# A change to a kernel

A Trainium2 kernel in Tile. Each change is traced through the code before it is run; then its result is given, and at the end why.

## The inputs

From the reference program:

~~~python
D_MODEL = 2048
BATCH = 1
SEQ = 256
DEPTH = 1
MIX_WIDTH = D_MODEL
GROUP_WIDTH = MIX_WIDTH // 4
RET_HEADS = 4
RET_DK = GROUP_WIDTH // (2 * RET_HEADS)
RET_DV = 2 * RET_DK
RET_CHUNK = 128
SSD_INNER = GROUP_WIDTH
SSD_HEADDIM = 64
SSD_HEADS = SSD_INNER // SSD_HEADDIM
SSD_GROUPS = 2
SSD_STATE = 128
SSD_CONV = 4
SSD_CHUNK = 128
SSD_CONV_DIM = SSD_INNER + 2 * SSD_GROUPS * SSD_STATE
DT_MIN = 1e-3
DT_MAX = 1e-1
DIFF_HEADS = 4
DIFF_HD = GROUP_WIDTH // (2 * DIFF_HEADS)
DIFF_QBLOCK = 128
DIL_HEADS = 8
DIL_HD = GROUP_WIDTH // DIL_HEADS
DIL_PATTERNS = ((128, 1), (512, 4), (2048, 16))
FFN_HIDDEN = -(-8 * D_MODEL // (3 * 256)) * 256
IN_COLS = sum(IN_SPLITS)
NORM_EPS = 1e-6
kernel_name = 'hybrid_parallel_head_group_block'
_first_inputs = setup_inputs
_narrow_inputs = setup_inputs
~~~

The reference program's inputs, by name, type and shape:

~~~text
x: float32 [1, 256, 2048]
norm_mix_pre: float32 [1, 2048]
w_in: float32 [1, 2048, 6152]
ret_norm: float32 [1, 512]
ssd_conv_w: float32 [1, 1024, 4]
ssd_conv_b: float32 [1, 1024]
ssd_dt_bias: float32 [1, 8]
ssd_a_log: float32 [1, 8]
ssd_d: float32 [1, 8]
ssd_norm: float32 [1, 512]
diff_lambda: float32 [1, 4, 64]
diff_norm: float32 [1, 128]
w_out: float32 [1, 2048, 2048]
norm_mix_post: float32 [1, 2048]
norm_ffn_pre: float32 [1, 2048]
w_gate: float32 [1, 2048, 5632]
w_up: float32 [1, 2048, 5632]
w_down: float32 [1, 5632, 2048]
norm_ffn_post: float32 [1, 2048]
~~~

## The kernel

This version passes the check below. Parts that the changes do not touch are left out, as marked.

~~~python
from contextlib import ExitStack
import numpy as np
import concourse.bass as bass
import concourse.tile as tile
from concourse import mybir
from concourse.masks import make_identity
from concourse._compat import with_exitstack
F32 = mybir.dt.float32
F32R = mybir.dt.float32r
AF = mybir.ActivationFunctionType
ALU = mybir.AluOpType
AX = mybir.AxisListType
P = 128
S = 256
D = 2048
KT = D // P
FF = 5632
EPS = 1e-6
NEG = -1e30
LAM_INIT = 0.2
W_IN_BLOCKS = [
    ("lv", 5640, 512), ("lq", 4616, 512), ("lk", 5128, 512),
    ("dq", 3080, 512), ("dk", 3592, 512), ("dv", 4104, 512),
    ("sx0", 2048, 384), ("sx1", 2432, 384), ("sx2", 2816, 264), ("sz", 1536, 512),
    ("rqk", 0, 512), ("rv", 512, 512), ("rg", 1024, 512),
]
WARM = 9
CK = 2
FFB = FF // 512
FKT = FF // P
S_UNITS = (0, 2, 4)
S_DOWN = ((0, 1, 5, 8), (0, 1, 3, 5, 7, 8, 10))
X_STEPS = [(0, 1), (1, 2), (2, 4), (4, 6), (6, 8), (8, 10), (10, 12), (12, 14), (14, 16)]
def _pieces(cols, n_kt):
    off, out = 0, []
    for n in cols:
        row = []
        for c in range(n_kt // CK):
            row.append((off, n))
            off += P * CK * n
        out.append(row)
    return out, off
def _pack(w, blocks, n_kt):
    parts = []
    for c0, n in blocks:
        b = w[:, c0:c0 + n].reshape(n_kt // CK, CK, P, n).transpose(0, 2, 1, 3)
        parts.append(np.ascontiguousarray(b).reshape(-1))
    return np.concatenate(parts)
def _pack4(wa, wb, blocks, n_kt):
    parts = []
    for (ca, cb, n) in blocks:
        a, b = (w[:, c:c + n].reshape(n_kt // 2, 2, P, n) for w, c in ((wa, ca), (wb, cb)))
        q = np.stack([a[:, 0], b[:, 1], b[:, 0], a[:, 1]], axis=2)
        parts.append(np.ascontiguousarray(q).reshape(-1))
    return np.concatenate(parts)
def _consts():
    p = np.arange(P, dtype=np.float64)
    h4 = np.arange(4, dtype=np.float64)
    gam = np.log1p(-np.exp2(-5.0 - h4))
    rel = np.arange(S, dtype=np.float64)[None, :] - p[:, None]
    ret = np.where(rel[:, None, :] >= 0, np.exp(gam[None, :, None] * np.maximum(rel, 0)[:, None, :]), 0.0) / 8.0
    dist = p[:, None] - np.arange(S, dtype=np.float64)[None, :] + P
    ok = dist >= 0
    s4 = np.exp2(-8.0 * (h4 + 1.0) / 4)
    dif = np.where(ok[:, None, :], -8.0 * s4[None, :, None] * dist[:, None, :], NEG)
    s8 = np.exp2(-8.0 * (np.arange(8, dtype=np.float64) + 1.0) / 8)
    cnt = ((dist <= 128).astype(np.float64) + (dist % 4 == 0) + (dist % 16 == 0)) * ok
    logc = np.where(cnt > 0, np.log(np.maximum(cnt, 1.0)), 0.0)
    dil = np.where((cnt > 0)[:, None, :], 8.0 * (logc[:, None, :] - s8[None, :, None] * dist[:, None, :]), NEG)
    tri = (p[:, None] <= p[None, :]).astype(np.float64)
    msk = np.concatenate([tri, np.ones((P, P)), tri, 1.0 - tri], axis=1)
    f = lambda a: np.ascontiguousarray(a.astype(np.float32).reshape(P, -1))
    return {"c_ret": f(ret), "c_dif": f(dif), "c_dil": f(dil), "c_msk": f(msk)}
@with_exitstack
def block_kernel(ctx: ExitStack, tc: tile.TileContext, I, out):
    nc = tc.nc
    big = ctx.enter_context(tc.tile_pool(name="big", bufs=34))
    wp = ctx.enter_context(tc.tile_pool(name="wp", bufs=4))
    t2p = ctx.enter_context(tc.tile_pool(name="t2p", bufs=4))
    cst = ctx.enter_context(tc.tile_pool(name="cst", bufs=1))
    sm = ctx.enter_context(tc.tile_pool(name="sm", bufs=2))
    ps_a = ctx.enter_context(tc.tile_pool(name="ps_a", bufs=4, space=bass.MemoryType.PSUM))
    ps_b = ctx.enter_context(tc.tile_pool(name="ps_b", bufs=2, space=bass.MemoryType.PSUM))
    ps_c = ctx.enter_context(tc.tile_pool(name="ps_c", bufs=2, space=bass.MemoryType.PSUM))
    dram = ctx.enter_context(tc.tile_pool(name="dram", bufs=1, space=bass.MemoryType.DRAM))
    count = {"b": 0, "t": 0}
    def T(shape, name, dt=F32):
        count["t"] += 1
        return big.tile(shape, dt, tag="t", name=f"{name}_{count['t']}")
    def T2(n, name):
        count["t"] += 1
        return t2p.tile([P, n], F32, tag="t2", name=f"{name}_{count['t']}")
    def mixps(name):
        count["b"] += 1
        pool = ps_b if count["b"] % 2 else ps_c
        return pool.tile([P, 512], F32, tag="b", name=f"{name}_{count['b']}")
    def accps(name):
        count["b"] += 1
        return ps_a.tile([P, 512], F32, tag="a", name=f"{name}_{count['b']}")
    ident = cst.tile([P, P], F32, name="ident")
    make_identity(nc, ident)
    mhalf = cst.tile([P, 8], F32, name="mhalf")
    nc.vector.memset(mhalf, -0.5)
    ones = cst.tile([P, P], F32, name="ones")
    nc.vector.memset(ones, 1.0)
    nc.scalar.activation(mhalf, mhalf, AF.Copy)
    wps = ps_c.tile([P, 512], F32, tag="b", name="warm_ps")
    for _ in range(WARM):
        nc.tensor.matmul(wps[:, :P], lhsT=ones, rhs=ones, start=True, stop=True)
    def late(ins):
        tc.keep_in_program_order(ins)
    def rsq(ss, n, k, name, rest=EPS):
        a = sm.tile([P, 8], F32, tag="rs_a", name=f"{name}_a")
        nc.gpsimd.tensor_scalar(a[:, :k], ss, 1.0 / n, rest, ALU.mult, ALU.add)
        r = cst.tile([P, 8], F32, name=f"{name}_r")
        nc.gpsimd.tensor_tensor(r[:, :k], a[:, :k], mhalf[:, :k], ALU.pow)
        return r
    def row_scale(ss, n, name):
        nc.vector.tensor_reduce(ss[:, 4:5], ss[:, 0:3], AX.X, ALU.add)
        nc.vector.tensor_scalar(ss[:, 4:5], ss[:, 4:5], 1.0 / n, EPS, ALU.mult, ALU.add)
        return rsq(ss[:, 3:4], n, 1, name, ss[:, 4:5])
    def bc(ap, n):
        return ap.unsqueeze(2).to_broadcast([ap.shape[0], ap.shape[1], n])
    def split_w(src, off, n, held=False, fine=False):
        raw = wp.tile([P, CK * 512], F32, tag="raw", bufs=5, name="raw")
        if held:
            hi, lo = (T([P, CK, 512], q, F32R) for q in ("hi", "lo"))
        else:
            hi, lo = (wp.tile([P, CK, 512], F32R, tag=q, name=q) for q in ("hi", "lo"))
        r3 = raw[:, :CK * n].rearrange("p (c n) -> p c n", c=CK)
        w3 = src[off:off + P * CK * n].rearrange("(p c n) -> p c n", p=P, c=CK)
        for k in [slice(k, k + 1) for k in range(CK)] if fine else [slice(0, CK)]:
            nc.sync.dma_start(r3[:, k, :], w3[:, k, :])
            nc.scalar.copy(hi[:, k, :n], r3[:, k, :])
            nc.vector.tensor_tensor(lo[:, k, :n], r3[:, k, :], hi[:, k, :n].bitcast(F32), ALU.subtract)
        return hi, lo
    def operand(name, n_kt):
        return [T([P, 2, 2, S], name, F32R) for _ in range(n_kt // 2)]
    def part(x, kt, i, cols=slice(0, S)):
        return x[kt // 2][:, kt % 2, i, cols]
    def mm3(acc, x, kt, half, ws, n, first, last):
        a, b = (part(x, kt, i, slice(half * P, (half + 1) * P)) for i in range(2))
        for d, (hi, lo) in zip(acc, ws):
            nc.tensor.matmul(d[:, :n], lhsT=a, rhs=hi[:, kt % CK, :n], start=first, stop=False)
            nc.tensor.matmul(d[:, :n], lhsT=a, rhs=lo[:, kt % CK, :n], start=False, stop=False)
        for d, (hi, lo) in zip(acc, ws):
            nc.tensor.matmul(d[:, :n], lhsT=b, rhs=hi[:, kt % CK, :n], start=False, stop=last)
    def gemm_T(x, src, row, n_kt, accs, group=1, between=None):
        for c0 in range(0, n_kt // CK, group):
            ws = []
            for c in range(c0, c0 + group):
                if between and c in between:
                    between[c]()
                ws.append(split_w(src, *row[c]))
            for j, d in enumerate(accs):
                cols = slice(j * P, (j + 1) * P)
                for k in range(group * CK):
                    kt = c0 * CK + k
                    hi, lo = ws[k // CK]
                    mms = [
                        (d, hi[:, k % CK, cols], x[kt // 2][:, kt % 2].rearrange("p a b -> p (a b)")),
                        (d[:, S:2 * S], lo[:, k % CK, cols], part(x, kt, 0)),
                    ]
                    if kt > 0:
                        mms.reverse()
                    for i, (o, l, r) in enumerate(mms):
                        nc.tensor.matmul(o, lhsT=l, rhs=r, start=kt == 0 and i == 0, stop=kt == n_kt - 1 and i == 1)
    def add_parts(dst, acc):
        nc.scalar.copy(dst, acc[:, :S])
        nc.vector.tensor_tensor(dst, dst, acc[:, S:2 * S], ALU.add)
    def gemm(x, srcs, rows, n, n_kt, accs, skew=0, held=(), between=None):
        n_c = n_kt // CK
        ws = {}
        def piece(c, half):
            if c not in ws:
                ws[c] = [split_w(src, *row[c], c in held) for src, row in zip(srcs, rows)]
            for k in range(CK):
                kt = c * CK + k
                mm3(accs[half], x, kt, half, ws[c], n, kt == 0, kt == n_kt - 1)
        for c in range(n_c + skew):
            if between and c in between:
                between[c]()
            if c < n_c:
                piece(c, 0)
            if c >= skew:
                piece(c - skew, 1)
    def split_T(ps, x, kt0, half):
        cols = slice(half * P, (half + 1) * P)
        for i in range(2):
            v = ps[:, i * 256:(i + 1) * 256].rearrange("p (a b) -> p a b", a=2)
            d1, d2 = (x[kt0 // 2 + i][:, :, q, cols] for q in range(2))
            nc.scalar.copy(d1, v)
            nc.vector.tensor_tensor(d2, v, d1.bitcast(F32), ALU.subtract)
    def spread(rs, name):
        ps = mixps(name)
        for h in range(2):
            d = t2p.tile([P, P], F32, tag="t2", name=f"{name}{h}")
            nc.vector.tensor_scalar(d, ident, rs[h][:, 0:1], None, ALU.mult)
            nc.tensor.matmul(ps[:, h * P:(h + 1) * P], lhsT=ones, rhs=d, start=True, stop=True)
        o = cst.tile([P, S], F32, tag="rs_bc", name=name)
        nc.vector.tensor_copy(o, ps[:, :S])
        return o
    def tr4(src, name, n=4):
        ps = mixps(name)
        for j in range(n):
            nc.tensor.transpose(ps[:, j * P:(j + 1) * P], src[:, j * P:(j + 1) * P], ident)
        return ps
    g_mix = cst.tile([P, KT], F32, name="g_mix")
    nc.scalar.dma_start(g_mix, I["g_mix"])
    xs = operand("xs", KT)
    def prep_x(k0, k1):
        n = k1 - k0
        raw = wp.tile([P, CK * 512], F32, tag="raw", bufs=5, name="rawx")
        nc.sync.dma_start(raw[:, :n * S], I["xT"][k0 * P * S:k1 * P * S].rearrange("(p f) -> p f", p=P))
        for k in range(n):
            kt = k0 + k
            v = raw[:, k * S:(k + 1) * S]
            a, b = part(xs, kt, 0), part(xs, kt, 1)
            nc.scalar.activation(a, v, AF.Copy, scale=g_mix[:, kt:kt + 1])
            nc.vector.scalar_tensor_tensor(b, v, g_mix[:, kt:kt + 1], a.bitcast(F32), ALU.mult, ALU.subtract)
    rs_x = []
    ss_x = [sm.tile([P, 3], F32, tag="ssx", name=f"ssx{h}") for h in range(2)]
    def x_stats(half, q):
        raw = wp.tile([P, CK * 512], F32, tag="raw", bufs=5, name="rawt")
        late(nc.sync.dma_start(raw, I["x"][half * P:(half + 1) * P, q * 1024:(q + 1) * 1024]))
        nc.scalar.activation(raw, raw, AF.Square, accum_out=ss_x[half][:, q:q + 1])
    def load_const(name, src, n):
        t = T([P, n], name)
        late(nc.sync.dma_start(t, src))
        return t
    w_rows, _ = _pieces([n for _, _, n in W_IN_BLOCKS], KT)
    col = {name: i for i, (name, _, _) in enumerate(W_IN_BLOCKS)}
    def project(name, between=None):
        i = col[name]
        n = W_IN_BLOCKS[i][2]
        accs = [[accps(f"{name}{h}")] for h in range(2)]
        gemm(xs, [I["w_in"]], [w_rows[i]], n, KT, accs, between=between)
        return [a[0] for a in accs], n
    def evict(name, func=None, between=None):
        accs, n = project(name, between)
        t = T([P, 2, n], name)
        for h in range(2):
            nc.scalar.activation(t[:, h, :], accs[h][:, :n], func or AF.Copy, scale=rs_x[h][:, 0:1])
        return t
    def project_T(name, out=None, between=None):
        i = col[name]
        nt = W_IN_BLOCKS[i][2] // P
        accs = [accps(f"{name}{j}") for j in range(nt)]
        gemm_T(xs, I["w_in"], w_rows[i], KT, accs, 2, between)
        if out is None:
            out = T([P, nt, S], name + "T")
        for j in range(nt):
            add_parts(out[:, j, :], accs[j])
            nc.vector.tensor_tensor(out[:, j, :], out[:, j, :], rs_bc[0], ALU.mult)
        return out
    ms = [None] * 4
    def mix_out(g, half, o):
        if ms[g] is None:
            ms[g] = operand("ms", 4)
        split_T(tr4(o, "mo"), ms[g], 0, half)
    def softmax_rows(sc, bias, h, stats, base, name):
        t = T2(384, name)
        mx, l = stats
        for i, (lo, hi, b0) in enumerate(((0, 256, 0), (256, 384, 128))):
            nc.vector.tensor_tensor_reduce(
                out=t[:, lo:hi], in0=sc[:, lo:hi], in1=bias[:, h * S + b0:(h + 1) * S], scale=1.0, scalar=-3.0e38,
                op0=ALU.add, op1=ALU.max, accum_out=mx[:, base + i:base + i + 1])
        nc.vector.tensor_scalar(mx[:, base:base + 2], mx[:, base:base + 2], -0.125, None, ALU.mult)
        for i, (lo, hi) in enumerate(((0, 256), (256, 384))):
            nc.scalar.activation(t[:, lo:hi], t[:, lo:hi], AF.Exp, bias=mx[:, base + i:base + i + 1], scale=0.125,
                                 accum_out=l[:, base + i:base + i + 1])
        return t
    def scores(qT, kT, j, name):
        ps = [mixps(f"{name}{i}") for i in range(2)]
        for o, q, k in ((slice(0, 256), slice(128, 256), slice(0, 256)), (slice(256, 384), slice(0, 128), slice(0, 128))):
            for i in range(2):
                r = slice(i * 64, (i + 1) * 64)
                nc.tensor.matmul(ps[i][:, o], lhsT=qT[r, j, q], rhs=kT[r, j, k], start=True, stop=True)
        return ps
    def pairs(n, name):
        ts_ = [T([P, 2, 384], name) for _ in range(n // 2)]
        return [ts_[i // 2][:, i % 2, :] for i in range(n)]
    def transpose_p(pt, p, name):
        ps = tr4(p, name, 3)
        nc.vector.tensor_copy(pt, ps[:, :384])
    def attend(pts, v, width, name):
        outs = []
        for qb in range(2):
            ps = mixps(name)
            for h, pt in enumerate(pts):
                o = ps[:, h * width:(h + 1) * width]
                if qb == 0:
                    nc.tensor.matmul(o, lhsT=pt[:, 256:384], rhs=v[:, 0, h * width:(h + 1) * width],
                                     start=True, stop=True)
                else:
                    for kb in range(2):
                        nc.tensor.matmul(o, lhsT=pt[:, kb * P:(kb + 1) * P], rhs=v[:, kb, h * width:(h + 1) * width],
# ... lines 298 to 302 left out
    prep_x(*steps.pop(0))
    for c in range(KT // CK):
        hl = split_w(I["w_in"], *w_rows[0][c], fine=c < 2)
        while steps and steps[0][0] <= 2 * c + 2:
            prep_x(*steps.pop(0))
        for half in range(2):
            for k in range(CK):
                kt = c * CK + k
                mm3(lv_acc[half], xs, kt, half, [hl], 512, kt == 0, kt == KT - 1)
    def dil_scores():
        mx_l, l_l = (cst.tile([P, 16], F32, name=f"{x}_l") for x in ("mx", "l"))
        pts = pairs(8, "lpt")
        for h in range(8):
            if h % 2 == 0:
                pair = scores(lqT, lkT, h // 2, f"ls{h}")
            sc = pair[h % 2]
            p = softmax_rows(sc, c_dil[h // 4], h % 4, (mx_l, l_l), 2 * h, f"l{h}")
            transpose_p(pts[h], p, f"lpt{h}")
        return pts, l_l
    def dil_out(pts, l_l):
        r_l = cst.tile([P, 16], F32, name="r_l")
        nc.vector.reciprocal(r_l, l_l)
        for qb, ps in enumerate(attend(pts, lv, 64, "lav")):
            o = T2(512, f"lo{qb}")
            r = r_l.rearrange("p (h q) -> p q h", q=2)[:, 1 - qb, :]
            nc.vector.tensor_tensor(o.rearrange("p (h d) -> p h d", h=8), ps.rearrange("p (h d) -> p h d", h=8),
                                    bc(r, 64), ALU.mult)
            mix_out(3, qb, o)
    def head_norm(ps, gain, name, o=None):
        ss = sm.tile([P, 4], F32, tag="ssh", name=name + "ss")
        sq = T2(512, name + "sq")
        nc.scalar.activation(sq, ps, AF.Square)
        nc.vector.tensor_reduce(ss, sq.rearrange("p (h d) -> p h d", h=4), AX.X, ALU.add)
        r = rsq(ss, 128, 4, name)
        if o is None:
            o = T2(512, name + "o")
        o3 = o.rearrange("p (h d) -> p h d", h=4)
        nc.vector.tensor_tensor(o3, ps.rearrange("p (h d) -> p h d", h=4), bc(r[:, :4], 128), ALU.mult)
        nc.vector.tensor_tensor(o3, o3, gain, ALU.mult)
        return o
    def dif_scores():
        c_dif = load_const("cdif", I["c_dif"], 1024)
        lam2 = cst.tile([P, 4], F32, name="lam2")
# ... lines 346 to 351 left out
        mx_d, l_d = (cst.tile([P, 16], F32, name=f"{x}_d") for x in ("mx", "l"))
        r_d = cst.tile([P, 16], F32, name="r_d")
# ... lines 354 to 367 left out
    def dif_out(pts):
        gd = small["g_dif"]
        nc.vector.tensor_scalar(gd, small["g_dif"], 1.0 - LAM_INIT, None, ALU.mult)
        return [head_norm(ps, gd.unsqueeze(1).to_broadcast([P, 4, 128]), f"dn{qb}")
                for qb, ps in enumerate(attend(pts, dv, 128, "dav"))]
    conv_raw = []
    dts = cst.tile([P, 2, 8], F32, name="dts")
# ... lines 375 to 390 left out
    def ssd_decay():
        dt2 = dts.rearrange("p a b -> p (a b)")
        sp = cst.tile([P, 5, 16], F32, name="sp")
# ... lines 394 to 405 left out
        dt_t = cst.tile([P, 2, 8], F32, name="dt_t")
        nc.vector.scalar_tensor_tensor(dt_t.rearrange("p a b -> p (a b)"), pl, 2.0, ab, ALU.mult, ALU.add)
        ea = cst.tile([P, 8], F32, name="ea")
        nc.scalar.activation(ea, small["a_log"], AF.Exp)
        a_t = cst.tile([P, 2, 8], F32, name="a_t")
# ... lines 411 to 414 left out
    def ssd_conv(*tiles):
        for j in tiles:
            xp = conv_raw[j // 3][:, j % 3, :]
            if j % 4 == 0:
                cx.append(T([P, 4, S], f"cx{j}"))
            c = T2(S, f"cc{j}")
            nc.scalar.activation(c, xp[:, 0:S], AF.Identity, scale=conv_w[:, j, 0:1], bias=conv_w[:, j, 4:5])
            for k in range(1, 4):
                nc.vector.scalar_tensor_tensor(c, xp[:, k:k + S], conv_w[:, j, k:k + 1], c, ALU.mult, ALU.add)
            nc.scalar.activation(cx[j // 4][:, j % 4, :], c, AF.Silu)
    def ssd_weights(dt_t, a_t):
        strict = msk[:, 384:512]
        def masked_a(half, mask, name):
            t = T([P, 8, P], name)
            a = a_t[:, half, :]
            if mask is None:
                nc.vector.tensor_copy(t, bc(a, P))
            else:
                nc.vector.tensor_tensor(t, mask.unsqueeze(1).to_broadcast([P, 8, P]), bc(a, P), ALU.mult)
            return t
        a0, a1, ao = masked_a(0, strict, "a0"), masked_a(1, strict, "a1"), masked_a(1, None, "ao")
        ps = mixps("tail")
        nc.tensor.matmul(ps[:, 0:8], lhsT=strict, rhs=a_t[:, 0, :], start=True, stop=True)
        tail = cst.tile([P, 8], F32, name="tail")
# ... lines 439 to 465 left out
    def ssd_out(xdt, xd, mts):
        for lb in range(2):
# ... lines 468 to 478 left out
            ss = sm.tile([P, 2], F32, tag="sss", name="sss")
# ... lines 480 to 489 left out
    def ret_scores():
        rts = pairs(4, "rt")
        for h in range(4):
            r = (h % 2) * 64
            qT, kT = rT[r:r + 64, h // 2, :], rT[r:r + 64, 2 + h // 2, :]
            ps = mixps(f"rs{h}")
            nc.tensor.matmul(ps[:, 0:256], lhsT=kT[:, 0:P], rhs=qT, start=True, stop=True)
            nc.tensor.matmul(ps[:, 256:384], lhsT=kT[:, P:S], rhs=qT[:, P:S], start=True, stop=True)
            t = rts[h]
            nc.vector.tensor_tensor(t[:, 0:256], ps[:, 0:256], c_ret[:, h * S:(h + 1) * S], ALU.mult)
            nc.vector.tensor_tensor(t[:, 256:384], ps[:, 256:384], c_ret[:, h * S:h * S + P], ALU.mult)
        return rts
    def ret_out(rts):
        r_out = T([P, 2, 512], "ro")
        for ib in range(2):
            ps = mixps(f"ry{ib}")
            for h in range(4):
# ... lines 507 to 510 left out
                else:
                    nc.tensor.matmul(o, lhsT=rts[h][:, P:S], rhs=v[:, 0, :], start=True, stop=False)
                    nc.tensor.matmul(o, lhsT=rts[h][:, S:384], rhs=v[:, 1, :], start=False, stop=True)
            head_norm(ps, small["g_ret"].rearrange("p (h d) -> p h d", h=4), f"rn{ib}", r_out[:, ib, :])
        return r_out
    def ret_gate(r_out):
        for ib in range(2):
            nc.vector.tensor_tensor(r_out[:, ib, :], r_out[:, ib, :], rg[:, ib, :], ALU.mult)
            mix_out(0, ib, r_out[:, ib, :])
    def x_scales():
        for h in range(2):
            nc.vector.tensor_tensor(ss_x[h][:, 2:3], ss_x[h][:, 0:1], ss_x[h][:, 1:2], ALU.add)
            rs_x.append(rsq(ss_x[h][:, 2:3], D, 1, f"rsx{h}"))
        rs_bc.append(spread(rs_x, "rsx_bc"))
        for h in range(2):
            nc.scalar.activation(lv[:, h, :], lv_acc[h][0], AF.Copy, scale=rs_x[h][:, 0:1])
    rs_bc = []
    lv = T([P, 2, 512], "lv")
    lqT = project_T("lq", between={
        2: lambda: x_stats(0, 0), 3: lambda: x_stats(0, 1), 4: lambda: x_stats(1, 0), 5: lambda: x_stats(1, 1),
        7: x_scales})
    c_dil = [load_const("cdil", I["c_dil"][:, i * 1024:(i + 1) * 1024], 1024) for i in range(2)]
    msk = cst.tile([P, 512], F32, name="msk")
    late(nc.sync.dma_start(msk, I["c_msk"]))
    small = {}
    for name, n in (("g_ret", 512), ("g_ssd", 512), ("g_dif", 128), ("dt_b", 8), ("a_log", 8), ("d_skip", 8),
                    ("lam", 256)):
        small[name] = cst.tile([P, n], F32, name=name)
        late(nc.sync.dma_start(small[name], I[name].partition_broadcast(P)))
    conv_w = cst.tile([P, 8, 5], F32, name="conv_w")
    late(nc.sync.dma_start(conv_w, I["conv"].rearrange("p (a b) -> p a b", a=8)))
    lkT = project_T("lk")
    dqT = project_T("dq")
# ... lines 544 to 553 left out
    sz = evict("sz", AF.Silu, between={
        2: lambda: ssd_conv(0), 3: lambda: ssd_conv(1), 4: lambda: [mix_out(2, qb, o) for qb, o in enumerate(dif)],
        5: lambda: ssd_conv(2), 6: lambda: ssd_conv(3), 7: lambda: ssd_conv(4)})
    rT = project_T("rqk", between={2: lambda: ssd_conv(5), 3: lambda: ssd_conv(6), 4: lambda: ssd_conv(7)})
    ssd = ssd_weights(*dec)
    c_ret = load_const("cret", I["c_ret"], 1024)
# ... lines 560 to 564 left out
    def bcast_load(name):
        ts_ = [T([P, 1024], f"{name}{q}") for q in range(2)]
        for q in range(2):
            late(nc.sync.dma_start(ts_[q], I[name][q * 1024:(q + 1) * 1024].partition_broadcast(P)))
        return ts_
    def norm_block(b, half, ps, gain, og, ss, name):
        j = t2p.tile([P, 512], F32, tag="t2", name=f"{name}j")
        nc.scalar.activation(j, ps, AF.Square, accum_out=ss[half][:, b:b + 1])
        nc.vector.tensor_tensor(og[half][b // 2][:, (b % 2) * 512:(b % 2 + 1) * 512], ps,
                                gain[b // 2][:, (b % 2) * 512:(b % 2 + 1) * 512], ALU.mult)
    g_post = bcast_load("g_post")
    ms[0] = operand("ms", 4)
    mk = ms[3] + ms[2] + ms[1] + ms[0]
    wo_rows, _ = _pieces([512] * 4, KT)
    og = [[T([P, 1024], f"og{h}{q}") for q in range(2)] for h in range(2)]
    ss_o = [cst.tile([P, 5], F32, name=f"sso{h}") for h in range(2)]
    for b in range(4):
        accs = [[accps(f"wo{b}{h}")] for h in range(2)]
        gemm(mk, [I["w_out"]], [wo_rows[b]], 512, KT, accs, *((8, (4, 5, 6, 7)) if b == 3 else ()),
             between={4: lambda: ret_gate(ret)} if b == 0 else None)
        for h in range(2):
            norm_block(b, h, accs[h][0], g_post, og, ss_o, f"wo{b}{h}")
    xr = [[T([P, 1024], f"xr{h}{q}") for q in range(2)] for h in range(2)]
    g_ffn = cst.tile([P, KT], F32, name="g_ffn")
    late(nc.sync.dma_start(g_ffn, I["g_ffn"]))
    for h in range(2):
        for q in range(2):
            late(nc.sync.dma_start(xr[h][q], I["x"][h * P:(h + 1) * P, q * 1024:(q + 1) * 1024]))
    hs = operand("hs", KT)
    rs_f, ss_f = [], []
    def residual(h):
        r = row_scale(ss_o[h], D, f"rso{h}")
        for b in range(4):
            cols = slice((b % 2) * 512, (b % 2 + 1) * 512)
            x = xr[h][b // 2][:, cols]
            nc.vector.scalar_tensor_tensor(x, og[h][b // 2][:, cols], r[:, 0:1], x, ALU.mult, ALU.add)
    def gained(h, b):
        ps = tr4(xr[h][b // 2][:, (b % 2) * 512:(b % 2 + 1) * 512], f"xT{h}{b}")
        for k in range(4):
            kt = b * 4 + k
            v = ps[:, k * P:(k + 1) * P]
            d1, d2 = (part(hs, kt, i, slice(h * P, (h + 1) * P)) for i in range(2))
            nc.scalar.activation(d1, v, AF.Copy, scale=g_ffn[:, kt:kt + 1])
            nc.vector.scalar_tensor_tensor(d2, v, g_ffn[:, kt:kt + 1], d1.bitcast(F32), ALU.mult, ALU.subtract)
    def x_norm(h):
        ss_f.append(cst.tile([P, 5], F32, name=f"ssf{h}"))
        for b in range(4):
            cols = slice((b % 2) * 512, (b % 2 + 1) * 512)
            nc.scalar.activation(T2(512, f"xj{h}{b}"), xr[h][b // 2][:, cols], AF.Square,
                                 accum_out=ss_f[h][:, b:b + 1])
        rs_f.append(row_scale(ss_f[h], D, f"rsf{h}"))
    x_mid = dram.tile([P, 4, 1024], F32, name="x_mid")
    def spill(h):
        for q in range(2):
            nc.sync.dma_start(x_mid[:, 2 * h + q, :], xr[h][q])
    residual(0)
    for b in range(4):
        gained(0, b)
    residual(1)
    def split_to(hi, lo, v):
        nc.scalar.copy(hi, v)
        nc.vector.tensor_tensor(lo, v, hi.bitcast(F32), ALU.subtract)
    def combine(x):
        s = T2(512, "cs").rearrange("p (j t) -> p j t", j=4)
        a11, a21, a12, a22 = (x[:, k, i * P:(i + 1) * P] for k in range(2) for i in range(2))
        nc.vector.tensor_tensor(s[:, 0, :], a21, a22, ALU.subtract)
        nc.vector.tensor_tensor(s[:, 1, :], s[:, 0, :], a11, ALU.subtract)
        nc.vector.tensor_tensor(s[:, 2, :], a11, a21, ALU.subtract)
        nc.vector.tensor_tensor(s[:, 3, :], a12, s[:, 1, :], ALU.add)
        o = T([P, 2, 4, P], "cmb", F32R)
        split_to(o[:, 0], o[:, 1], s)
        return o
    def load4(src, i):
        n = 4 * P * 512
        w = src[i * n:(i + 1) * n].rearrange("(p c n) -> p c n", p=P, c=4)
        out = []
        for k in range(2):
            raw = wp.tile([P, CK * 512], F32, tag="raw", bufs=5, name="raw")
            r3 = raw.rearrange("p (c n) -> p c n", c=CK)
            nc.sync.dma_start(r3, w[:, 2 * k:2 * k + 2, :])
            out.append(r3)
        return out
    def split_new(v):
        hi, lo = (wp.tile([P, CK, 512], F32R, tag=q, name=q) for q in ("hi", "lo"))
        n = v.shape[1]
        split_to(hi[:, :n, :], lo[:, :n, :], v)
        return hi, lo
    def bank(m, name):
        if name not in m:
            pool, tag = {"m": (ps_a, "a"), "q": (ps_a, "a")}.get(
                name[0], (ps_b if name in ("b2", "b3") else ps_c, "b"))
            m[name] = pool.tile([P, 512], F32, tag=tag, name=f"{name}_{count['t']}")
            return m[name], True
        return m[name], False
    def mm1(m, name, xa, xb, hi, lo, last):
        o, first = bank(m, name)
        nc.tensor.matmul(o, lhsT=xa, rhs=hi, start=first, stop=False)
        nc.tensor.matmul(o, lhsT=xa, rhs=lo, start=False, stop=False)
        nc.tensor.matmul(o, lhsT=xb, rhs=hi, start=False, stop=last)
    def xpart(x, u, k, h):
        return [x[u][:, k, i, h * P:(h + 1) * P] for i in range(2)]
    def seven(m, src, i, x, u, cmb, last):
        ad, bc_ = load4(src, i)
        ta, tb = T([P, 2, 512], "ta"), T([P, 2, 512], "tb")
        nc.vector.tensor_tensor(ta, ad, bc_[:, 0:1, :].to_broadcast([P, 2, 512]), ALU.add)
        w0 = split_new(ad)
        nc.vector.tensor_tensor(tb[:, 0, :], ta[:, 0, :], ad[:, 1, :], ALU.add)
        nc.vector.tensor_tensor(tb[:, 1, :], tb[:, 0, :], bc_[:, 1, :], ALU.add)
        wa = split_new(ta)
        wc = split_new(bc_[:, 1:2, :])
        wb = split_new(tb)
        s = lambda j: [cmb[:, i, j, :] for i in range(2)]
        for name, (xa, xb), (hi, lo), k in (
                ("m1", xpart(x, u, 0, 0), w0, 0), ("b3", s(3), w0, 1), ("q5", s(0), wa, 0), ("m7", s(2), wa, 1),
                ("b2", xpart(x, u, 1, 0), wc, 0), ("m6", s(1), wb, 0), ("b4", xpart(x, u, 1, 1), wb, 1)):
            mm1(m, name, xa, xb, hi[:, k, :], lo[:, k, :], last and name[0] != "b")
    def eight(m, src, i, x, u, last=False, halves=(0, 1), ws=None):
        if ws is None:
            ws = [split_new(v) for v in load4(src, i)]
        (w0, w1) = ws
        for h in halves:
            for name, k, (hi, lo), j in (("b2" if h == 0 else "b4", 0, w0, 0), ("b3" if h == 0 else "b8", 1, w0, 1),
                                         ("b3" if h == 0 else "b8", 0, w1, 0), ("b2" if h == 0 else "b4", 1, w1, 1)):
                end = last and (name, j) in (("b3", 0), ("b8", 0), ("b2", 1), ("b4", 1)) and w1 is ws[1] and j + k == (
                    0 if name in ("b3", "b8") else 2)
                mm1(m, name, *xpart(x, u, k, h), hi[:, j, :], lo[:, j, :], end)
        return ws
    def sums(m, g, v):
        nc.scalar.copy(g[:, 0, :], m["m1"])
        nc.vector.tensor_tensor(v[:, 0, :], g[:, 0, :], m["m6"], ALU.add)
        nc.vector.tensor_tensor(g[:, 1, :], v[:, 0, :], m["m7"], ALU.add)
        nc.vector.tensor_tensor(v[:, 0, :], v[:, 0, :], m["q5"], ALU.subtract)
        nc.vector.tensor_tensor(v[:, 1, :], m["q5"], g[:, 1, :], ALU.subtract)
    def join(m, g, v, h):
        if h == 0:
            nc.vector.tensor_tensor(g[:, 0, :], g[:, 0, :], m["b2"], ALU.add)
            nc.vector.tensor_tensor(v[:, 0, :], m["b3"], v[:, 0, :], ALU.subtract)
        else:
            nc.vector.tensor_tensor(g[:, 1, :], g[:, 1, :], m["b4"], ALU.add)
            nc.vector.tensor_tensor(v[:, 1, :], v[:, 1, :], m["b8"], ALU.add)
    cmb = {}
    def combine_hs(u):
        x = T2(512, f"cx{u}").rearrange("p (k t) -> p k t", k=2)
        nc.vector.tensor_tensor(x, hs[u][:, :, 0, :].bitcast(F32), hs[u][:, :, 1, :].bitcast(F32), ALU.add)
        cmb[u] = combine(x)
    fr, _ = _pieces([512], KT)
    accs = [[accps(f"ff{h}{i}") for i in range(2)] for h in range(2)]
    gemm(hs, [I["w_g"], I["w_u"]], [fr[0], fr[0]], 512, KT, accs, 4, (2, 3, 4, 7),
         {1: lambda: gained(1, 0), 2: lambda: gained(1, 1), 3: lambda: gained(1, 2), 4: lambda: gained(1, 3),
          5: lambda: [x_norm(h) for h in range(2)], 6: lambda: combine_hs(S_UNITS[0]),
          8: lambda: combine_hs(S_UNITS[1]), 9: lambda: combine_hs(S_UNITS[2])})
    for h in range(2):
        spill(h)
    sg = []
    for h in range(2):
        sg.append(t2p.tile([P, 512], F32, tag="t2", name=f"sg{h}"))
        nc.scalar.activation(sg[h], accs[h][0], AF.Silu, scale=rs_f[h][:, 0:1])
        nc.vector.scalar_tensor_tensor(sg[h], accs[h][1], rs_f[h][:, 0:1], sg[h], ALU.mult, ALU.mult)
    ft, fs, fcmb = [], {}, {}
    def turn(b, f):
        ft.append(T([P, 4, S], f"ft{b}"))
        for h in range(2):
            ps = ps_c.tile([P, 512], F32, tag="b", name=f"fT{b}{h}")
            for j in range(4):
                nc.tensor.transpose(ps[:, j * P:(j + 1) * P], f[h][:, j * P:(j + 1) * P], ident)
            nc.scalar.copy(ft[b][:, :, h * P:(h + 1) * P], ps.rearrange("p (a b) -> p a b", a=4))
    def hidden(u):
        if u in fs:
            return
        v = ft[u // 2][:, 2 * (u % 2):2 * (u % 2) + 2, :]
        fs[u] = operand("fs", 2)[0]
        split_to(fs[u][:, :, 0, :], fs[u][:, :, 1, :], v)
        if u in S_DOWN[0] + S_DOWN[1]:
            fcmb[u] = combine(v)
    f = sg
    for b in range(1, FFB):
        m = {}
        g, v = T([P, 2, 512], "g"), T([P, 2, 512], "v")
        for u in range(KT // CK):
            i = (b - 1) * (KT // CK) + u
            if u in S_UNITS:
                seven(m, I["w_gu"], i, hs, u, cmb[u], u == S_UNITS[-1])
            else:
                eight(m, I["w_gu"], i, hs, u, u == KT // CK - 1)
            if u == 0:
                turn(b - 1, f)
            if u == S_UNITS[-1] + 1:
                sums(m, g, v)
            if u == 6 and b >= FFB - 2:
                hidden(b - FFB + 2)
        for h in range(2):
            join(m, g, v, h)
        for h in range(2):
            nc.scalar.activation(g[:, h, :], g[:, h, :], AF.Silu, scale=rs_f[h][:, 0:1])
            nc.vector.scalar_tensor_tensor(v[:, h, :], v[:, h, :], rs_f[h][:, 0:1], g[:, h, :], ALU.mult, ALU.mult)
        f = [v[:, h, :] for h in range(2)]
    n_u = FKT // CK
    oe = [[None, None], [None, None]]
    ss_e = [cst.tile([P, 5], F32, name=f"sse{h}") for h in range(2)]
    for q in range(2):
        g_end = T([P, 1024], f"g_end{q}")
        late(nc.sync.dma_start(g_end, I["g_end"][q * 1024:(q + 1) * 1024].partition_broadcast(P)))
        m = {}
        held = {}
        g = v = None
        skew = 2 if q == 1 else 0
        def out_half(h):
            join(m, g, v, h)
            oe[h][q] = T([P, 1024], f"oe{h}{q}")
            for j, t in enumerate((g, v)):
                k = t2p.tile([P, 512], F32, tag="t2", name=f"wd{q}{h}j")
                nc.scalar.activation(k, t[:, h, :], AF.Square, accum_out=ss_e[h][:, 2 * q + j:2 * q + j + 1])
                nc.vector.tensor_tensor(oe[h][q][:, j * 512:(j + 1) * 512], t[:, h, :],
                                        g_end[:, j * 512:(j + 1) * 512], ALU.mult)
        for u in range(n_u):
            hidden(u)
            i = q * n_u + u
            if u in S_DOWN[q]:
                seven(m, I["w_down"], i, fs, u, fcmb[u], u == S_DOWN[q][-1])
            elif u < n_u - skew:
                eight(m, I["w_down"], i, fs, u, u == n_u - 1)
            else:
                held[u] = eight(m, I["w_down"], i, fs, u, u == n_u - 1, halves=(0,))
            if q == 0 and u == 1:
                turn(FFB - 1, f)
            if u == S_DOWN[q][-1] + 1:
                g, v = T([P, 2, 512], "g"), T([P, 2, 512], "v")
                sums(m, g, v)
        if q == 1:
            xr = [[T([P, 1024], f"xe{h}{k}") for k in range(2)] for h in range(2)]
            for h in range(2):
                for k in range(2):
                    late(nc.sync.dma_start(xr[h][k], x_mid[:, 2 * h + k, :]))
        out_half(0)
        for u, ws in held.items():
            eight(m, None, None, fs, u, u == n_u - 1, halves=(1,), ws=ws)
        if q == 0:
            out_half(1)
            continue
        for h in range(2):
# ... lines 805 to 807 left out
            for b in range(4):
                cols = slice((b % 2) * 512, (b % 2 + 1) * 512)
                x = xr[h][b // 2][:, cols]
                nc.vector.scalar_tensor_tensor(x, oe[h][b // 2][:, cols], r[:, 0:1], x, ALU.mult, ALU.add)
                nc.sync.dma_start(out[h * P:(h + 1) * P, b * 512:(b + 1) * 512], x)
def _layout(i):
    x = np.ascontiguousarray(i["x"][0])
    xT = x.reshape(S, KT, P).transpose(2, 1, 0).reshape(P, KT * S)
    wo = i["w_out"][0]
    wo = np.concatenate([wo[g * 512:(g + 1) * 512] for g in (3, 2, 1, 0)], axis=0)
    wg, wu = i["w_gate"][0], i["w_up"][0]
    c4 = [(b * 512, 512) for b in range(4)]
    cw = np.concatenate([i["ssd_conv_w"][0], i["ssd_conv_b"][0][:, None]], axis=1)
    arrays = {
        "x": x,
        "xT": np.concatenate([xT[:, a * S:b * S].reshape(-1) for a, b in X_STEPS]),
        "g_mix": i["norm_mix_pre"][0].reshape(KT, P).T,
        "g_ffn": i["norm_ffn_pre"][0].reshape(KT, P).T,
        "g_post": i["norm_mix_post"][0],
        "g_end": i["norm_ffn_post"][0],
# ... lines 828 to 834 left out
        "conv": cw.reshape(8, P, 5).transpose(1, 0, 2).reshape(P, 40),
        "w_in": _pack(i["w_in"][0], [(c, n) for _, c, n in W_IN_BLOCKS], KT),
        "w_out": _pack(wo, c4, KT),
        "w_g": _pack(wg, [(0, 512)], KT),
        "w_u": _pack(wu, [(0, 512)], KT),
        "w_gu": _pack4(wg, wu, [(b * 512, b * 512, 512) for b in range(1, FFB)], KT),
        "w_down": _pack4(i["w_down"][0], i["w_down"][0], [(0, 512, 512), (1024, 1536, 512)], FKT),
        **_consts(),
    }
    return {k: np.ascontiguousarray(v) for k, v in arrays.items()}
def kernel(**inputs):
    import concourse.bacc as bacc
    from concourse.bass_utils import run_bass_kernel_spmd
    arrays = _layout({k: np.asarray(v) for k, v in inputs.items()})
    nc = bacc.Bacc("TRN2", target_bir_lowering=False, num_devices=1)
    aps = {
        k: nc.dram_tensor(f"in_{k}", a.shape, mybir.dt.from_np(a.dtype), kind="ExternalInput").ap()
        for k, a in arrays.items()
    }
    out = nc.dram_tensor("out_0", (S, D), F32, kind="ExternalOutput").ap()
    with tile.TileContext(nc) as tc:
        block_kernel(tc, aps, out)
    r = run_bass_kernel_spmd(nc, [{f"in_{k}": a for k, a in arrays.items()}], core_ids=[0])
    return r.results[0]["out_0"].reshape(1, S, D)
~~~

## The check

Each version is built for the chip and then run in the instruction-level simulator with its race detector on. The run must end, and the outputs must be finite and agree with the reference within bounds. A version can fail by a data race, a semaphore race, a deadlock, NaN or inf, wrong values, a read of memory that it has not written, or a refusal by the build. The simulator fills memory that was never written with NaN and refuses most reads of bytes that still belong to an earlier tile. Tile gives a tile its slot at its first write; tiles of one tag take their slots in the order in which the code first writes them, while other ready work may be reordered; a deadlock over slots is found when the kernel is built.

## Change 1, to the kernel above

~~~diff
--- before.py
+++ after.py
@@ -28,8 +28,8 @@
 CK = 2
 FFB = FF // 512
 FKT = FF // P
-S_UNITS = (0, 2, 4)
-S_DOWN = ((0, 1, 5, 8), (0, 1, 3, 5, 7, 8, 10))
+S_UNITS = (0, 2, 4, 6)
+S_DOWN = ((1, 5, 9, 13), (1, 3, 5, 7, 9, 11, 13))
 X_STEPS = [(0, 1), (1, 2), (2, 4), (4, 6), (6, 8), (8, 10), (10, 12), (12, 14), (14, 16)]
 def _pieces(cols, n_kt):
     off, out = 0, []
@@ -50,7 +50,7 @@
     parts = []
     for (ca, cb, n) in blocks:
         a, b = (w[:, c:c + n].reshape(n_kt // 2, 2, P, n) for w, c in ((wa, ca), (wb, cb)))
-        q = np.stack([a[:, 0], b[:, 1], b[:, 0], a[:, 1]], axis=2)
+        q = np.stack([a[:, 0], b[:, 0], b[:, 1], a[:, 1]], axis=2)
         parts.append(np.ascontiguousarray(q).reshape(-1))
     return np.concatenate(parts)
 def _consts():
@@ -74,7 +74,7 @@
 @with_exitstack
 def block_kernel(ctx: ExitStack, tc: tile.TileContext, I, out):
     nc = tc.nc
-    big = ctx.enter_context(tc.tile_pool(name="big", bufs=34))
+    big = ctx.enter_context(tc.tile_pool(name="big", bufs=31))
     wp = ctx.enter_context(tc.tile_pool(name="wp", bufs=4))
     t2p = ctx.enter_context(tc.tile_pool(name="t2p", bufs=4))
     cst = ctx.enter_context(tc.tile_pool(name="cst", bufs=1))
@@ -122,7 +122,7 @@
     def bc(ap, n):
         return ap.unsqueeze(2).to_broadcast([ap.shape[0], ap.shape[1], n])
     def split_w(src, off, n, held=False, fine=False):
-        raw = wp.tile([P, CK * 512], F32, tag="raw", bufs=5, name="raw")
+        raw = wp.tile([P, CK * 512], F32, tag="raw", bufs=8, name="raw")
         if held:
             hi, lo = (T([P, CK, 512], q, F32R) for q in ("hi", "lo"))
         else:
@@ -210,7 +210,7 @@
     xs = operand("xs", KT)
     def prep_x(k0, k1):
         n = k1 - k0
-        raw = wp.tile([P, CK * 512], F32, tag="raw", bufs=5, name="rawx")
+        raw = wp.tile([P, CK * 512], F32, tag="raw", bufs=8, name="rawx")
         nc.sync.dma_start(raw[:, :n * S], I["xT"][k0 * P * S:k1 * P * S].rearrange("(p f) -> p f", p=P))
         for k in range(n):
             kt = k0 + k
@@ -221,7 +221,7 @@
     rs_x = []
     ss_x = [sm.tile([P, 3], F32, tag="ssx", name=f"ssx{h}") for h in range(2)]
     def x_stats(half, q):
-        raw = wp.tile([P, CK * 512], F32, tag="raw", bufs=5, name="rawt")
+        raw = wp.tile([P, CK * 512], F32, tag="raw", bufs=8, name="rawt")
         late(nc.sync.dma_start(raw, I["x"][half * P:(half + 1) * P, q * 1024:(q + 1) * 1024]))
         nc.scalar.activation(raw, raw, AF.Square, accum_out=ss_x[half][:, q:q + 1])
     def load_const(name, src, n):
@@ -634,14 +634,15 @@
         o = T([P, 2, 4, P], "cmb", F32R)
         split_to(o[:, 0], o[:, 1], s)
         return o
-    def load4(src, i):
+    def load4(src, i, *parts):
         n = 4 * P * 512
         w = src[i * n:(i + 1) * n].rearrange("(p c n) -> p c n", p=P, c=4)
         out = []
-        for k in range(2):
-            raw = wp.tile([P, CK * 512], F32, tag="raw", bufs=5, name="raw")
-            r3 = raw.rearrange("p (c n) -> p c n", c=CK)
-            nc.sync.dma_start(r3, w[:, 2 * k:2 * k + 2, :])
+        for k in parts:
+            raw = wp.tile([P, CK * 512], F32, tag="raw", bufs=8, name="raw")
+            v = w[:, k, :]
+            r3 = raw[:, :v.shape[1] * 512].rearrange("p (c n) -> p c n", c=v.shape[1])
+            nc.sync.dma_start(r3, v)
             out.append(r3)
         return out
     def split_new(v):
@@ -663,32 +664,45 @@
         nc.tensor.matmul(o, lhsT=xb, rhs=hi, start=False, stop=last)
     def xpart(x, u, k, h):
         return [x[u][:, k, i, h * P:(h + 1) * P] for i in range(2)]
-    def seven(m, src, i, x, u, cmb, last):
-        ad, bc_ = load4(src, i)
-        ta, tb = T([P, 2, 512], "ta"), T([P, 2, 512], "tb")
-        nc.vector.tensor_tensor(ta, ad, bc_[:, 0:1, :].to_broadcast([P, 2, 512]), ALU.add)
-        w0 = split_new(ad)
-        nc.vector.tensor_tensor(tb[:, 0, :], ta[:, 0, :], ad[:, 1, :], ALU.add)
-        nc.vector.tensor_tensor(tb[:, 1, :], tb[:, 0, :], bc_[:, 1, :], ALU.add)
-        wa = split_new(ta)
-        wc = split_new(bc_[:, 1:2, :])
-        wb = split_new(tb)
-        s = lambda j: [cmb[:, i, j, :] for i in range(2)]
-        for name, (xa, xb), (hi, lo), k in (
-                ("m1", xpart(x, u, 0, 0), w0, 0), ("b3", s(3), w0, 1), ("q5", s(0), wa, 0), ("m7", s(2), wa, 1),
-                ("b2", xpart(x, u, 1, 0), wc, 0), ("m6", s(1), wb, 0), ("b4", xpart(x, u, 1, 1), wb, 1)):
-            mm1(m, name, xa, xb, hi[:, k, :], lo[:, k, :], last and name[0] != "b")
     def eight(m, src, i, x, u, last=False, halves=(0, 1), ws=None):
         if ws is None:
-            ws = [split_new(v) for v in load4(src, i)]
-        (w0, w1) = ws
+            ws = [split_new(v) for v in load4(src, i, slice(0, 2), slice(2, 4))]
         for h in halves:
-            for name, k, (hi, lo), j in (("b2" if h == 0 else "b4", 0, w0, 0), ("b3" if h == 0 else "b8", 1, w0, 1),
-                                         ("b3" if h == 0 else "b8", 0, w1, 0), ("b2" if h == 0 else "b4", 1, w1, 1)):
-                end = last and (name, j) in (("b3", 0), ("b8", 0), ("b2", 1), ("b4", 1)) and w1 is ws[1] and j + k == (
-                    0 if name in ("b3", "b8") else 2)
-                mm1(m, name, *xpart(x, u, k, h), hi[:, j, :], lo[:, j, :], end)
+            n0, n1 = ("b2", "b3") if h == 0 else ("b4", "b8")
+            for name, k, w, j in ((n0, 0, 0, 0), (n1, 0, 0, 1), (n1, 1, 1, 0), (n0, 1, 1, 1)):
+                hi, lo = ws[w]
+                mm1(m, name, *xpart(x, u, k, h), hi[:, j, :], lo[:, j, :], last and w == 1)
         return ws
+    def fifteen(m, src, i, x, u, cmb, last):
+        s = lambda j: [cmb[:, i, j, :] for i in range(2)]
+        def prod(*items):
+            for name, (xa, xb), (hi, lo), k in items:
+                mm1(m, name, xa, xb, hi[:, k, :], lo[:, k, :], last and name[0] != "b")
+        def part8(w):
+            k = 0 if w is w0e else 1
+            for h in range(2):
+                names = ("b2", "b3") if h == 0 else ("b4", "b8")
+                for j in range(2):
+                    mm1(m, names[j ^ k], *xpart(x, u + 1, k, h), w[0][:, j, :], w[1][:, j, :], False)
+        ad, ta, c_ = load4(src, i, slice(0, 3, 2), slice(0, 2), slice(3, 4))
+        n = 4 * P * 512
+        nc.gpsimd.dma_start(ta, src[i * n:(i + 1) * n].rearrange("(p c n) -> p c n", p=P, c=4)[:, 1:3, :],
+                            accum_op=ALU.add)
+        tb = T([P, 2, 512], "tb")
+        r0, r1 = load4(src, i + 1, slice(0, 2), slice(2, 4))
+        w0 = split_new(ad)
+        prod(("m1", xpart(x, u, 0, 0), w0, 0), ("b3", s(3), w0, 1))
+        w0e = split_new(r0)
+        nc.vector.tensor_tensor(tb[:, 0, :], ta[:, 0, :], ad[:, 1, :], ALU.add)
+        nc.vector.tensor_tensor(tb[:, 1, :], tb[:, 0, :], c_[:, 0, :], ALU.add)
+        part8(w0e)
+        wa = split_new(ta)
+        prod(("q5", s(0), wa, 0), ("m7", s(2), wa, 1))
+        wc = split_new(c_)
+        wb = split_new(tb)
+        prod(("b2", xpart(x, u, 1, 0), wc, 0), ("m6", s(1), wb, 0), ("b4", xpart(x, u, 1, 1), wb, 1))
+        w1 = split_new(r1)
+        part8(w1)
     def sums(m, g, v):
         nc.scalar.copy(g[:, 0, :], m["m1"])
         nc.vector.tensor_tensor(v[:, 0, :], g[:, 0, :], m["m6"], ALU.add)
@@ -711,8 +725,7 @@
     accs = [[accps(f"ff{h}{i}") for i in range(2)] for h in range(2)]
     gemm(hs, [I["w_g"], I["w_u"]], [fr[0], fr[0]], 512, KT, accs, 4, (2, 3, 4, 7),
          {1: lambda: gained(1, 0), 2: lambda: gained(1, 1), 3: lambda: gained(1, 2), 4: lambda: gained(1, 3),
-          5: lambda: [x_norm(h) for h in range(2)], 6: lambda: combine_hs(S_UNITS[0]),
-          8: lambda: combine_hs(S_UNITS[1]), 9: lambda: combine_hs(S_UNITS[2])})
+          5: lambda: [x_norm(h) for h in range(2)], **{c: (lambda u=u: combine_hs(u)) for c, u in zip((6, 8, 9, 10), S_UNITS)}})
     for h in range(2):
         spill(h)
     sg = []
@@ -743,15 +756,15 @@
         for u in range(KT // CK):
             i = (b - 1) * (KT // CK) + u
             if u in S_UNITS:
-                seven(m, I["w_gu"], i, hs, u, cmb[u], u == S_UNITS[-1])
-            else:
+                fifteen(m, I["w_gu"], i, hs, u, cmb[u], u == S_UNITS[-1])
+            elif u - 1 not in S_UNITS:
                 eight(m, I["w_gu"], i, hs, u, u == KT // CK - 1)
             if u == 0:
                 turn(b - 1, f)
-            if u == S_UNITS[-1] + 1:
+            if u == 4 and b >= FFB - 2:
+                hidden(b - FFB + 2)
+            if u == S_UNITS[-1]:
                 sums(m, g, v)
-            if u == 6 and b >= FFB - 2:
-                hidden(b - FFB + 2)
         for h in range(2):
             join(m, g, v, h)
         for h in range(2):
@@ -777,17 +790,20 @@
                 nc.vector.tensor_tensor(oe[h][q][:, j * 512:(j + 1) * 512], t[:, h, :],
                                         g_end[:, j * 512:(j + 1) * 512], ALU.mult)
         for u in range(n_u):
-            hidden(u)
             i = q * n_u + u
             if u in S_DOWN[q]:
-                seven(m, I["w_down"], i, fs, u, fcmb[u], u == S_DOWN[q][-1])
+                fifteen(m, I["w_down"], i, fs, u, fcmb[u], u == S_DOWN[q][-1])
+            elif u - 1 in S_DOWN[q]:
+                pass
             elif u < n_u - skew:
                 eight(m, I["w_down"], i, fs, u, u == n_u - 1)
             else:
                 held[u] = eight(m, I["w_down"], i, fs, u, u == n_u - 1, halves=(0,))
-            if q == 0 and u == 1:
+            if q == 0 and u == 0:
                 turn(FFB - 1, f)
-            if u == S_DOWN[q][-1] + 1:
+            if u + 2 < n_u:
+                hidden(u + 2)
+            if u == S_DOWN[q][-1]:
                 g, v = T([P, 2, 512], "g"), T([P, 2, 512], "v")
                 sums(m, g, v)
         if q == 1:
~~~

### Trace

1. Hunks in the diff's order.
 - `S_UNITS` and `S_DOWN` get new unit lists.
 - `_pack4` stores slots a0, b0, b1, a1.
 - `big` goes from 34 to 31 slots (tag `t`), and `raw` from 5 to 8 (tag `raw`).
 - `load4` takes slices.
 - `seven` goes. `eight` is rewritten. `fifteen` handles units u and u+1, adds an accumulating DMA into `ta`, and writes banks m1, q5, m7, m6, b2, b3, b4, b8.
 - `combine_hs` now runs for four units.
 - The gate/up loop moves `hidden` and `sums`, and the down loop moves `turn`, `hidden` and `sums`.

2. SBUF space. A `big` slot is [P,1024] fp32, 4 KiB per partition, and `raw` is CK*512 fp32, also 4 KiB. Three slots leave one and three enter the other, so those two pools keep their sum. No space refusal follows from this.

3. Does the new packing agree with its readers? `slice(0, 3, 2)` gives `ad` = a0, b1. `ta` starts as a0, b0, and the added slots 1:3 are b0, b1, so `ta` = a0+b0, b0+b1. The old code made ad + b0 = a0+b0, b1+b0, the same values. `c_` = a1. `tb[0]` = a0+b0+b1 and `tb[1]` adds a1, as before. In `eight`, (n0,k0)=a0, (n1,k0)=b0, (n1,k1)=b1, (n0,k1)=a1. In `part8`, `names[j ^ k]` gives b2:a0, b3:b0, then b3:b1, b2:a1, and likewise b4/b8 for the other half. The values agree.

4. Is the accumulating DMA legal and ordered? It is issued from `nc.gpsimd`, and the Trainium skill's DMA page allows accumulate there only. Both sides are fp32, so there is no cast. It writes the same tile `ta` that the sync DMA wrote, and Tile tracks that write-after-write with a semaphore wait. The skill's requirement to wait for the earlier DMA is met by that tracked dependency.

5. Names inside `fifteen`. `part8(w0e)` runs after `w0e` is bound. `part8(w1)` takes k=1 because `w is w0e` is false. Unit u+1 is never visited by itself: `elif u - 1 not in S_UNITS` skips 1, 3, 5, 7, and `pass` does so in the down loop. `combine_hs(6)` is called at c=10, within the 12 trips (8 + skew 4). `fcmb` is needed first for unit 1, which `hidden(1)` makes at b=10, u=4, and `hidden(0)` comes at b=9. In the down loop `hidden(u + 2)` supplies units 2 to 21. Reads follow writes.

6. Stop flags. With `S_UNITS[-1] = 6`, the last writes to b2, b3, b4 and b8 in the gate/up loop come from `part8(w1)` with `False`. The stop flag has no observable effect on hardware. Whether the builder objects is not shown, so the verdict does not rest on it.

7. PSUM slots at b=1, u=0. `bank` puts m1, q5, m7, m6 in `ps_a` (4 slots), b2 and b3 in `ps_b` (2), and b4 and b8 in `ps_c` (2). Old unit 0 ran `seven`, which opened b4 only. `turn(0, f)` then used the second `ps_c` slot for its two `fT` tiles in turn, and b8 opened at u=1. Now `fifteen` at u=0 calls `part8(w0e)`, whose h=1 loop writes b4 and b8. Both `ps_c` slots are taken before `turn(b - 1, f)` allocates `ps_c.tile(... name=f"fT{b}{h}")`. They stay taken until `join(m, g, v, 1)` reads `m["b4"]` and `m["b8"]` at the end of this b.

8. Can `turn` simply be delayed past `join`, since other ready work may be reordered? Its output `ft[0]` comes from `T([P, 4, S], ...)`, tag `t`, first written by `nc.scalar.copy(ft[b]...)` after the transposes. Later in code order, the same tag has first writes to `tb` of unit 2 (`tensor_tensor(tb[:, 0, :], ...)`) and to `g` and `v` in `sums` at u=6. Tiles of one tag are first written in code order, so those must follow the write of `ft[0]`.

 The chain is: the `ft[0]` write needs the `fT` transposes. `fT` needs a `ps_c` slot. The slot needs `join`. `join` needs `g` and `v` from `sums`, plus the final b4 and b8 products, which include unit 2's `wb` made from `tb`. Both `tb` and `g` wait behind `ft[0]`. That is a closed cycle on every schedule, and it does not depend on the number of `big` slots.

9. A middle trip and the down loop. At any b from 2 to 10 the same u=0 order holds. In the down loop with q=0, `eight` at u=0 opens b2, b3, b4 and b8, and then `turn(FFB - 1, f)` asks `ps_c` for a slot. The same cycle forms there with `tb` of unit 1.

10. Are 31 slots enough in any case? Near the end of q=0, all 22 `fs` tiles must exist, and all are read again in q=1. `fcmb` holds units 1, 3, 5, 7, 9, 11, 13, which is 7 tiles, all needed in q=1. `g_end` adds 1 and `g`, `v` add 2, live until `out_half(1)`. The total is 32 before any `oe`. The two `oe` tiles bring it to 34, which equals the old `bufs=34`: the old union {0,1,3,5,7,8,10} also had 7 entries.

 With 31 slots, writing `fs[21]` cannot get a slot. `g` and `v` are released only after `join` has b banks that depend on `fs[21]`, and `fs` and `fcmb` wait for q=1. No earlier release exists in the printed lines. This is a second slot deadlock, independent of step 8.

11. Weighing. Values, names and the accumulating DMA hold up. Two slot cycles remain, both certain: the `ps_c`/tag `t` cycle at b=1 comes first, and the `big` shortage in the down loop comes later. Slot deadlocks are found when the kernel is built, before any run can show values. The left-out parts do not enter either cycle. The forecast is a deadlock.

Verdict before the run: it deadlocks (chance of passing: 3 in 100).

### Result

The version deadlocked.

~~~text
DeadlockException: Deadlock detected!
Tile fT00_4316 (needed by I-4317, InstMatmult from kernel.py::742) is waiting for a slot of tag 'b' of pool 'ps_c' (bufs=2); all of that tag's slots are held by b4_157_4261, b8_157_4265.
Tile raw_4421 (needed by I-4422, InstDMACopy from kernel.py::645) is waiting for a slot of tag 'raw' (without tag= or offset=, a tile's tag is its name) of pool 'wp' (bufs=8); all of that tag's slots are held by raw_4328, raw_4330, raw_4332, raw_4338, raw_4411, raw_4413, raw_4415, raw_4419.
If the tiles on a line above must be live at the same time, raise bufs= for their tag or give some of them another tag.
  line 871, in kernel: with tile.TileContext(nc) as tc:
~~~

## Trying a fix

Steps 7 to 10 found it. The first tile line is theirs: `fT00` waits while `b4_157` and `b8_157` hold both `ps_c` slots. The eight `raw` holders on the second line are loads queued behind. Step 9's `turn(FFB - 1, f)` repeats the slip; step 10's `big` shortage would follow, and `raw` must return its space.

~~~diff
--- before.py
+++ after.py
@@ -75,5 +75,5 @@
 def block_kernel(ctx: ExitStack, tc: tile.TileContext, I, out):
     nc = tc.nc
-    big = ctx.enter_context(tc.tile_pool(name="big", bufs=31))
+    big = ctx.enter_context(tc.tile_pool(name="big", bufs=34))
     wp = ctx.enter_context(tc.tile_pool(name="wp", bufs=4))
     t2p = ctx.enter_context(tc.tile_pool(name="t2p", bufs=4))
@@ -123,5 +123,5 @@
         return ap.unsqueeze(2).to_broadcast([ap.shape[0], ap.shape[1], n])
     def split_w(src, off, n, held=False, fine=False):
-        raw = wp.tile([P, CK * 512], F32, tag="raw", bufs=8, name="raw")
+        raw = wp.tile([P, CK * 512], F32, tag="raw", bufs=5, name="raw")
         if held:
             hi, lo = (T([P, CK, 512], q, F32R) for q in ("hi", "lo"))
@@ -211,5 +211,5 @@
     def prep_x(k0, k1):
         n = k1 - k0
-        raw = wp.tile([P, CK * 512], F32, tag="raw", bufs=8, name="rawx")
+        raw = wp.tile([P, CK * 512], F32, tag="raw", bufs=5, name="rawx")
         nc.sync.dma_start(raw[:, :n * S], I["xT"][k0 * P * S:k1 * P * S].rearrange("(p f) -> p f", p=P))
         for k in range(n):
@@ -222,5 +222,5 @@
     ss_x = [sm.tile([P, 3], F32, tag="ssx", name=f"ssx{h}") for h in range(2)]
     def x_stats(half, q):
-        raw = wp.tile([P, CK * 512], F32, tag="raw", bufs=8, name="rawt")
+        raw = wp.tile([P, CK * 512], F32, tag="raw", bufs=5, name="rawt")
         late(nc.sync.dma_start(raw, I["x"][half * P:(half + 1) * P, q * 1024:(q + 1) * 1024]))
         nc.scalar.activation(raw, raw, AF.Square, accum_out=ss_x[half][:, q:q + 1])
@@ -640,5 +640,5 @@
         out = []
         for k in parts:
-            raw = wp.tile([P, CK * 512], F32, tag="raw", bufs=8, name="raw")
+            raw = wp.tile([P, CK * 512], F32, tag="raw", bufs=5, name="raw")
             v = w[:, k, :]
             r3 = raw[:, :v.shape[1] * 512].rearrange("p (c n) -> p c n", c=v.shape[1])
@@ -684,5 +684,6 @@
                 names = ("b2", "b3") if h == 0 else ("b4", "b8")
                 for j in range(2):
-                    mm1(m, names[j ^ k], *xpart(x, u + 1, k, h), w[0][:, j, :], w[1][:, j, :], False)
+                    mm1(m, names[j ^ k], *xpart(x, u + 1, k, h), w[0][:, j, :], w[1][:, j, :],
+                        last and k == 1 and x is hs)
         ad, ta, c_ = load4(src, i, slice(0, 3, 2), slice(0, 2), slice(3, 4))
         n = 4 * P * 512
@@ -756,10 +757,10 @@
         for u in range(KT // CK):
             i = (b - 1) * (KT // CK) + u
+            if u == 0:
+                turn(b - 1, f)
             if u in S_UNITS:
                 fifteen(m, I["w_gu"], i, hs, u, cmb[u], u == S_UNITS[-1])
             elif u - 1 not in S_UNITS:
                 eight(m, I["w_gu"], i, hs, u, u == KT // CK - 1)
-            if u == 0:
-                turn(b - 1, f)
             if u == 4 and b >= FFB - 2:
                 hidden(b - FFB + 2)
@@ -792,4 +793,6 @@
         for u in range(n_u):
             i = q * n_u + u
+            if q == 0 and u == 0:
+                turn(FFB - 1, f)
             if u in S_DOWN[q]:
                 fifteen(m, I["w_down"], i, fs, u, fcmb[u], u == S_DOWN[q][-1])
@@ -800,6 +803,4 @@
             else:
                 held[u] = eight(m, I["w_down"], i, fs, u, u == n_u - 1, halves=(0,))
-            if q == 0 and u == 0:
-                turn(FFB - 1, f)
             if u + 2 < n_u:
                 hidden(u + 2)
~~~

Each `turn` now takes `ps_c` before b4 and b8 open, and its copies free both slots. The `big` peak is 22 `fs`, 7 `fcmb`, `g_end`, `g`, `v` and two `oe`: 34 of 34. `fifteen` holds at most five `raw`, of 5; the pools' space sum is unchanged. The stop flag of step 6 is also set on the last gate/up writes. Residual risks are the exact slot fits, the accumulating DMA in the race detector, and numerical bounds. Chance of passing: 83 in 100.

The patched version passed the check.

The run confirms that the slot cycles are gone and that the accumulating DMA passes; the patched version was not run on a chip. It cures the fault: b4 and b8 open after `turn`. It gives up `turn` behind the first unit's products and the deeper `raw`. The `bufs` and stop-flag hunks were not tested alone. "loads queued behind" is wrong: the eight holders have slots, and `raw_4421` waits.

## Why change 1 failed

Tile gives slots at first write, in code order per tag. A temporary that shares a tag with accumulators must therefore get its slot before they fill the tag, or after they can be read without it. Before the change, `seven` opened only b4 at u=0, so `turn` had the other `ps_c` slot, and b8 opened at u=1.

On a chip. The build stops while the instructions are being ordered, so no program exists and nothing reaches a chip.

The trace in hindsight. Steps 7 and 8 decided it. Step 9 names the same form in the down loop, which the message does not show.

Step 10's total of 32 before any `oe` holds once `ft[10]` is released. While `fs[21]` is being written, `ft[10]` is still read by `hidden(21)`, so 22 + 7 + 1 + 2 + 1 = 33 tiles are live. Either count exceeds 31, but no run tested that shortage: the patched version has 34 slots again.

The patched version keeps `_pack4` and the accumulating DMA, so its pass bears out steps 3 and 4. It also sets the stop flag of step 6, so whether `False` there would be refused stays open. No step rested on left-out lines.

To carry over. When a fused step opens more long-lived PSUM accumulators, recount the slots of their tag at each temporary allocated before those accumulators are read. Then check whether the temporary's consumer precedes, in a shared SBUF tag, tiles that the accumulators still need.
